# A change to a kernel

A Trainium2 kernel in Tile for eight cores. Each change is traced through the code before it is run; then its result is given, and at the end why.

## The inputs

From the reference program:

~~~python
D_MODEL = 2048
BATCH = 1
SEQ = 256
DEPTH = 1
RWKV_WIDTH = 1024
RWKV_HEAD_DIM = 64
RWKV_HEADS = RWKV_WIDTH // RWKV_HEAD_DIM
DECAY_LORA = 64
ICLR_LORA = 64
GN_EPS = 64e-5
MOBA_WIDTH = 1024
MOBA_HEAD_DIM = 64
MOBA_HEADS = MOBA_WIDTH // MOBA_HEAD_DIM
MOBA_BLOCK = 256
MOBA_TOPK = 3
QUERY_CHUNK = 16
RMS_EPS = 1e-6
NEG_INF = -1e30
IN_SPLITS = (RWKV_WIDTH, RWKV_WIDTH, RWKV_WIDTH, RWKV_WIDTH, DECAY_LORA, ICLR_LORA,
             MOBA_WIDTH, MOBA_WIDTH, MOBA_WIDTH, MOBA_WIDTH, D_MODEL, D_MODEL)
IN_COLS = 4 * RWKV_WIDTH + DECAY_LORA + ICLR_LORA + 4 * MOBA_WIDTH + 2 * D_MODEL
kernel_name = "hybrid_rwkv7_moba_gated_block"
_first_inputs = setup_float32
_narrow_inputs = setup_float32
~~~

The reference program's inputs, by name, type and shape, before any split over the cores:

~~~text
x: bfloat16 [1, 256, 2048]
norm_w: bfloat16 [1, 2048]
w_in: bfloat16 [1, 2048, 12416]
mu_r: bfloat16 [1, 1024]
mu_k: bfloat16 [1, 1024]
mu_v: bfloat16 [1, 1024]
mu_w: bfloat16 [1, 64]
mu_a: bfloat16 [1, 64]
w0: bfloat16 [1, 1024]
w_decay_up: bfloat16 [1, 64, 1024]
a0: bfloat16 [1, 1024]
w_iclr_up: bfloat16 [1, 64, 1024]
k_k: bfloat16 [1, 1024]
k_a: bfloat16 [1, 1024]
r_k: bfloat16 [1, 1024]
gn_w: bfloat16 [1, 1024]
gn_b: bfloat16 [1, 1024]
q_norm_w: bfloat16 [1, 64]
k_norm_w: bfloat16 [1, 64]
w_proj_rwkv: bfloat16 [1, 1024, 2048]
w_proj_moba: bfloat16 [1, 1024, 2048]
w_out: bfloat16 [1, 2048, 2048]
~~~

## The kernel

This version passes the check below.

~~~python
import contextlib
import numpy as np
import ml_dtypes
import concourse.bass as bass
import concourse.tile as tile
from concourse import mybir
from concourse.libnrt import (PhysicalAddress, get_dma_mask_from_physical, logical_to_physical_core_id)
ALL8 = ("core_a", "core_b", "hbm")
BF = mybir.dt.bfloat16
F32 = mybir.dt.float32
I32 = mybir.dt.int32
U16 = mybir.dt.uint16
AL = mybir.AluOpType
AF = mybir.ActivationFunctionType
AX = mybir.AxisListType
T = 256
KT = 16
CDEC = float(np.exp(-0.5))
def input_shard_spec():
    spec = {}
    for n in ("mu_r", "mu_k", "mu_v", "w0", "a0", "k_k", "k_a", "r_k", "gn_w", "gn_b"):
        spec[n] = (None, ALL8)
    for n in ("w_decay_up", "w_iclr_up", "w_proj_rwkv", "w_proj_moba", "w_out"):
        spec[n] = (None, None, ALL8)
    return spec
def _consts():
    i = np.arange(128)
    blk = (i[:, None] // 64) == (i[None, :] // 64)
    eye = np.eye(128)
    ii = i % 64
    j = np.arange(64)
    low = (j[None, :] < ii[:, None]) * 1.0
    upp = (j[None, :] > ii[:, None]) * 1.0
    c = [
        eye,
        eye - blk / 64.0,
        blk * 1.0,
        low, upp, low, upp,
        (j[None, :] == ii[:, None]) * 1.0,
        np.zeros((128, 64)),
        (i[:, None] < i[None, :]) * 1.0,
        (i[:, None] <= i[None, :]) * 1.0,
        (i[:, None] <= i[None, :]) * 1.0,
        np.where(i[None, :] > i[:, None], -1e30, 0.0),
    ]
    return np.concatenate(c, axis=1).astype(ml_dtypes.bfloat16)
def kernel(tc, ins, outs):
    nc = tc.nc
    out = outs[0]
    V, S, G, P = nc.vector, nc.scalar, nc.gpsimd, nc.tensor
    pid = nc.sync.partition_id()
    x = ins["x"][0]
    win = ins["w_in"][0].rearrange("(kt p) n -> p kt n", p=128)
    cdram = nc.inline_tensor(_consts(), name="kconsts")
    with (
        tc.sbuf_pool(name="sb", bufs=1) as sb,
        tc.sbuf_pool(name="lv", bufs=3) as lv,
        tc.psum_pool(name="ps", bufs=1) as ps,
    ):
        def st(shape, dt, name):
            return sb.tile(shape, dt, name=name)
        def pmm(shape, name, dt=F32):
            return ps.tile(shape, dt, name=name, tag="mm", bufs=2)
        def pc(shape, name, dt=F32):
            return ps.tile(shape, dt, name=name, tag="c", bufs=2)
        def pt(shape, name, dt=F32):
            return ps.tile(shape, dt, name=name, tag="t", bufs=2)
        yb_loc = st([128, T], BF, "yb_loc")
        yb_all = st([128, 8, T], BF, "yb_all")
        ya_loc = [st([128, 128], BF, f"ya_loc{h}") for h in range(2)]
        ya_all = [st([128, 8, 128], BF, f"ya_all{h}") for h in range(2)]
        m_loc = [st([128, n, 128], BF, f"m_loc{i}") for i, n in enumerate((2, 1, 1))]
        m_all = [st([128, 8, n, 128], BF, f"m_all{i}") for i, n in enumerate((2, 1, 1))]
        o_pieces = {(c, a): (st([128, n], BF, f"o_loc{c}{a}"), st([128, 8, n], BF, f"o_all{c}{a}"))
                    for c, a, n in ((0, 0, 256), (1, 0, 256))}
        shared = [yb_all, *ya_all, *m_all, *(p[1] for p in o_pieces.values())]
        with tc.collective(
            replica_groups=[list(range(8))], shared_outs=[t[:] for t in shared], sems=8
        ) as cc:
            sem_of = dict(zip([id(t) for t in shared], cc.sems))
            def gather(dst, src, pat):
                sem = sem_of[id(dst)]
                inc = cc.remote_dma_broadcast_einops(dst[:], src[:], remote_sem=sem, repeat=pat)
                cc.wait_inc(sem, inc, acquire=[dst[:]])
            warm = st([128, 8], F32, "warm")
            V.memset(warm[:], 0.0)
            zer = st([128, 384], BF, "zer")
            V.memset(zer[:], 0.0)
            rowsA = st([16, 128], BF, "rowsA")
            rowsB = st([8, 128], BF, "rowsB")
            V.memset(rowsB[:], 0.0)
            rowsC = st([8, 128], BF, "rowsC")
            V.memset(rowsC[:], 0.0)
            xs = st([128, 2, 2048], BF, "xs")
            ident = st([128, 128], BF, "ident")
            cst = st([128, 9, 128], BF, "cst")
            cent, ones_b, causal, eye64 = cst[:, 0], cst[:, 1], cst[:, 8], cst[:, 4, 0:64]
            upper, blk64 = cst[:, 5:8].bitcast(U16), cst[:, 2:4].bitcast(U16)
            wup = st([128, 128], BF, "wup")
            early = ("w0", "a0", "mu_l", "mu_k", "k_k", "k_a")
            late = ("mu_r", "r_k", "mu_v", "gn_w", "gn_b", "q_norm_w", "k_norm_w")
            def vrow(eng, n):
                t, i = (rowsB, early.index(n)) if n in early else (rowsC, late.index(n))
                if n in ("q_norm_w", "k_norm_w"):
                    eng.dma_start(out=t[i:i + 1, :].rearrange("p (a b) -> p a b", a=2),
                                  in_=ins[n][0:1, :].unsqueeze(1).broadcast_to([1, 2, 64]))
                elif n == "mu_l":
                    eng.dma_start(out=t[i:i + 1, 0:64], in_=ins["mu_w"][0:1, :])
                    eng.dma_start(out=t[i:i + 1, 64:128], in_=ins["mu_a"][0:1, :])
                else:
                    eng.dma_start(out=t[i:i + 1, :], in_=ins[n][0:1, :])
            def wload(name, base, width, dyn=True, cut=1):
                t = st([128, KT, width], BF, name)
                for i in range(cut):
                    ks = slice(i * KT // cut, (i + 1) * KT // cut)
                    src = win[:, ks, bass.ds(pid * width + base, width)] if dyn else win[:, ks, base:base + width]
                    nc.sync.dma_start(out=t[:, ks], in_=src)
                return t
            S.dma_start(out=rowsA[:], in_=ins["norm_w"][0].rearrange("(a b) -> a b", b=128))
            S.dma_start(out=ident[:], in_=cdram[:, 0:128])
            S.activation(out=warm[:], in_=warm[:], func=AF.Exp)
            for h in range(2):
                for tt in range(2):
                    nc.sync.dma_start(out=xs[:, tt, h * 1024:(h + 1) * 1024],
                                      in_=x[tt * 128:(tt + 1) * 128, h * 1024:(h + 1) * 1024])
            vrow(S, "mu_l")
            for n in ("w0", "a0"):
                vrow(G, n)
            G.dma_start(out=wup[0:64, :], in_=ins["w_decay_up"][0])
            G.dma_start(out=wup[64:128, :], in_=ins["w_iclr_up"][0])
            w_l = st([128, KT, 128], BF, "w_l")
            for h in range(2):
                ks = slice(8 * h, 8 * h + 8)
                nc.sync.dma_start(out=w_l[:, ks], in_=win[:, ks, 4096:4224])
                for n in (("mu_k", "k_k", "k_a"), ())[h]:
                    vrow(nc.sync, n)
            w_k = wload("w_k", 1024, 128, cut=4)
            for n in ("mu_r", "r_k"):
                vrow(nc.sync, n)
            cview = cdram[:, 128:1280].rearrange("p (a b) -> p a b", b=128)
            nc.sync.dma_start(out=cst[:, 0:2], in_=cview[:, 0:2])
            w_gb = st([128, KT, 256], BF, "w_gb")
            for h in range(2):
                ks = slice(8 * h, 8 * h + 8)
                nc.sync.dma_start(out=w_gb[:, ks], in_=win[:, ks, bass.ds(pid * 256 + 10368, 256)])
                for n in (("mu_v", "gn_w"), ("gn_b",))[h]:
                    vrow(nc.sync, n)
            nc.sync.dma_start(out=cst[:, 2:5], in_=cview[:, 2:5])
            for n in ("q_norm_w", "k_norm_w"):
                vrow(nc.sync, n)
            w_r = wload("w_r", 0, 128)
            nc.sync.dma_start(out=cst[:, 5:9], in_=cview[:, 5:9])
            w_v = wload("w_v", 2048, 128)
            w_q = wload("w_q", 4224, 128)
            w_kq = wload("w_kq", 5248, 128)
            w_za = wload("w_za", 3072, 128)
            w_zb = wload("w_zb", 7296, 128)
            w_vq = wload("w_vq", 6272, 128)
            w_ga = wload("w_ga", 8320, 256)
            w_m = st([128, 8, 256], BF, "w_m")
            nc.sync.dma_start(out=w_m[:], in_=ins["w_proj_moba"][0].rearrange("(kt p) n -> p kt n", p=128))
            w_r2 = st([128, 8, 256], BF, "w_r2")
            nc.sync.dma_start(out=w_r2[:], in_=ins["w_proj_rwkv"][0].rearrange("(kt p) n -> p kt n", p=128))
            w_o = st([128, KT, 256], BF, "w_o")
            xo = st([128, 2, 256], BF, "xo")
            def load_wo(h, eng):
                ks = slice(8 * h, 8 * h + 8)
                eng.memset(w_o[0:1, 8 * h, 0:1], 0.0)
                nc.sync.dma_start(out=w_o[:, ks],
                                  in_=ins["w_out"][0].rearrange("(kt p) n -> p kt n", p=128)[:, ks])
            nhalf = st([128, 8], F32, "nhalf")
            V.memset(nhalf[:], -0.5)
            PE, DVE, ACT, POOL = (mybir.EngineType.PE, mybir.EngineType.DVE, mybir.EngineType.Activation,
                                  mybir.EngineType.Pool)
            order = contextlib.ExitStack()
            order.enter_context(tc.manual_schedule(engines={PE, DVE, ACT}))
            head = contextlib.ExitStack()
            head.enter_context(tc.manual_schedule(engines={POOL}))
            X = ps.tile([128, 3, 2, 64], F32, name="X", tag="X", bufs=1)
            for _ in range(11):
                P.matmul(X[:].rearrange("p a b c -> p (a b c)"), lhsT=zer[:, 0:128], rhs=zer[:], start=True,
                         stop=False, skip_group_check=True)
            ones = st([128, 128], F32, "ones")
            G.memset(ones[:], 1.0)
            one = st([128, T], F32, "one")
            G.memset(one[:], 1.0)
            cs = st([128, T + 1], F32, "cs")
            G.memset(cs[:, 0:1], 0.0)
            ss = st([128, 2, 3], F32, "ss")
            G.memset(ss[:, 0, 2:3], 0.0)
            sqj = st([128, 2, 1024], BF, "sqj")
            def sumsq(eng, tt, piece, lo_, hi_, eps=0.0):
                sl = xs[:, tt, lo_:hi_]
                acc_ = ss[:, tt, piece:piece + 1]
                if eng is S:
                    S.activation(out=sqj[:, 0, 0:hi_ - lo_], in_=sl, func=AF.Square, scale=2048 ** -0.5, accum_out=acc_)
                else:
                    V.tensor_tensor_reduce(out=sqj[:, 1, 0:hi_ - lo_], in0=sl, in1=sl, scale=1.0 / 2048, scalar=eps,
                                           op0=AL.mult, op1=AL.add, accum_out=acc_)
            def rsqrt_pool(src, n, scale, eps, name):
                v = st([128, n], F32, f"{name}_v")
                V.tensor_scalar(out=v[:], in0=src, scalar1=scale, scalar2=eps, op0=AL.mult, op1=AL.add)
                r = st([128, n], F32, f"{name}_r")
                G.tensor_tensor(out=r[:], in0=v[:], in1=nhalf[:, 0:n], op=AL.pow)
                return r
            sumsq(V, 0, 0, 0, 1024, 1e-6)
            sumsq(S, 1, 0, 0, 1024)
            vpsA = pc([128, 16], "vpsA", BF)
            P.transpose(out=vpsA[:], in_=rowsA[:], identity=ident[0:16, 0:16])
            gv = st([128, 16], F32, "gv")
            V.tensor_copy(out=gv[:], in_=vpsA[:])
            hT = [None] * KT
            def pz(shape, name, dt=F32):
                return ps.tile(shape, dt, name=name, tag="Z", bufs=1)
            TPS = (pc, pmm, pt, pt, pc, pz, pc, pt)
            def transposed(q, eng, between=None):
                tp = TPS[q]([128, 2, T], f"tp{q}", BF)
                for tt in range(2):
                    for j in range(2):
                        kt = q * 2 + j
                        P.transpose(out=tp[:, j, tt * 128:(tt + 1) * 128], in_=xs[:, tt, kt * 128:(kt + 1) * 128],
                                    identity=ident[:])
                ht = st([128, 2, T], BF, f"hT{q}")
                if eng is S:
                    for j in range(2):
                        S.activation(out=ht[:, j], in_=tp[:, j], func=AF.Copy,
                                     scale=gv[:, 2 * q + j:2 * q + j + 1])
                        if between and not j:
                            between()
                else:
                    for j in range(2):
                        V.tensor_scalar(out=ht[:, j], in0=tp[:, j], scalar1=gv[:, 2 * q + j:2 * q + j + 1],
                                        scalar2=None, op0=AL.mult)
                hT[2 * q:2 * q + 2] = [ht[:, 0], ht[:, 1]]
            sumsq(S, 0, 1, 1024, 2048)
            sumsq(S, 1, 1, 1024, 1536)
            transposed(0, V)
            sumsq(V, 1, 2, 1536, 2048, 1e-6)
            for q, eng in ((1, V), (2, V), (3, S), (4, V)):
                transposed(q, eng)
            vx = st([128, 2], F32, "vx")
            G.tensor_tensor(out=vx[:], in0=ss[:, :, 0], in1=ss[:, :, 2], op=AL.add)
            G.tensor_tensor(out=vx[:], in0=vx[:], in1=ss[:, :, 1], op=AL.add)
            rstd = st([128, 2], F32, "rstd")
            G.tensor_tensor(out=rstd[:], in0=vx[:], in1=nhalf[:, 0:2], op=AL.pow)
            dgs = [st([128, 128], F32, f"dg{tt}") for tt in range(2)]
            transposed(5, S, lambda: S.activation(out=dgs[0][:], in_=ident[:], func=AF.Copy, scale=rstd[:, 0:1]))
            V.tensor_scalar(out=dgs[1][:], in0=ident[:], scalar1=rstd[:, 1:2], scalar2=None, op0=AL.mult)
            transposed(6, S)
            def proj(w, name, c0=0, alloc=pmm):
                acc = alloc([128, T], name)
                for kt in range(KT):
                    P.matmul(acc[:], lhsT=w[:, kt, c0:c0 + 128], rhs=hT[kt], start=kt == 0, stop=kt == KT - 1)
                    yield
                return acc
            def proj_tok(w, name):
                acc = pmm([128, 2, 128], name)
                for kt in range(KT):
                    for tt in range(2):
                        P.matmul(acc[:, tt], lhsT=hT[kt][:, tt * 128:(tt + 1) * 128], rhs=w[:, kt],
                                 start=kt + tt == 0, stop=kt == KT - 1, skip_group_check=True)
                    yield
                return acc
            def scaled(acc, name):
                p = st([128, T], F32, f"p_{name}")
                V.tensor_tensor(out=p[:], in0=acc[:], in1=rB[:], op=AL.mult)
                return p
            def shifted(acc, dst, name, omu, mu):
                p = scaled(acc, name)
                V.tensor_scalar(out=dst[:], in0=p[:], scalar1=omu, scalar2=None, op0=AL.mult)
                V.scalar_tensor_tensor(out=dst[:, 1:T], in0=p[:, 0:T - 1], scalar=mu, in1=dst[:, 1:T],
                                       op0=AL.mult, op1=AL.add)
            def advance(gen, n):
                for _ in range(n):
                    next(gen)
            def finished(gen):
                while True:
                    try:
                        next(gen)
                    except StopIteration as e:
                        return e.value
            thb = st([128, 2, T], F32, "th_gb")
            tha = st([128, 2, T], F32, "th_ga")
            waiting = []
            def flush(n=-1):
                while waiting and n:
                    waiting.pop(0)()
                    n -= 1
            def do_gb(cg):
                acc = yield from proj(w_gb, f"acc_gb{cg}", cg * 128)
                def evacuate():
                    p = scaled(acc, f"gb{cg}")
                    S.activation(out=thb[:, cg], in_=p[:], func=AF.Tanh, scale=0.5)
                waiting.append(evacuate)
            def do_ga(c):
                cl = slice(c * 128, (c + 1) * 128)
                acc = pmm([128, 2, 128], f"acc_ga{c}")
                for kt in range(KT):
                    for cg in range(2):
                        P.matmul(acc[:, cg], lhsT=w_ga[:, kt, cg * 128:(cg + 1) * 128], rhs=hT[kt][:, cl],
                                 start=kt + cg == 0, stop=kt == KT - 1, skip_group_check=True)
                    yield
                def evacuate():
                    p = st([128, 2, 128], F32, f"p_ga{c}")
                    V.tensor_tensor(out=p[:], in0=acc[:], in1=rB[:, cl].unsqueeze(1).broadcast_to([128, 2, 128]),
                                    op=AL.mult)
                    S.activation(out=tha[:, :, cl], in_=p[:], func=AF.Tanh, scale=0.5)
                waiting.append(evacuate)
            rS, rk = st([128, T], F32, "rS"), st([128, T], BF, "rk")
            qkw = st([128, 1], F32, "qkw")
            def do_r():
                acc = yield from proj(w_r, "acc_r")
                shifted(acc, rS, "rS", om["mu_r"][:], col["mu_r"])
                V.tensor_tensor(out=RA[:, :, 1], in0=rS[:].rearrange("p (c t) -> p c t", c=2), in1=Ei[:, :, 1:129],
                                op=AL.mult)
                V.scalar_tensor_tensor(out=rk[:], in0=rS[:], scalar=col["r_k"], in1=k2[:], op0=AL.mult, op1=AL.mult)
            vS = st([128, T], BF, "vS")
            def do_v():
                acc = yield from proj(w_v, "acc_v")
                shifted(acc, vS, "vS", om["mu_v"][:], col["mu_v"])
            raws = {}
            caus3 = st([128, 3, 128], BF, "caus3")
            def do_tok(nm, w):
                acc = (yield from proj_tok(w, f"acc_{nm}"))[:].rearrange("p a (h d) -> p (a h) d", h=2)
                if nm == "q":
                    raws[nm] = st([128, 4, 64], F32, f"raw_{nm}")
                    S.copy(out=raws[nm][:], in_=acc)
                else:
                    raws[nm] = acc
            zs = st([128, T], F32, "zs")
            def do_za():
                acc = yield from proj(w_za, "acc_za")
                p = []
                def evacuate():
                    p.append(scaled(acc, "za"))
                def gate():
                    thz = st([128, T], F32, "thz")
                    S.activation(out=thz[:], in_=p[0][:], func=AF.Tanh, scale=0.5)
                    V.scalar_tensor_tensor(out=zs[:], in0=thz[:], scalar=1.0, in1=p[0][:], op0=AL.add, op1=AL.mult)
                waiting.extend((evacuate, gate))
            def do_vq():
                acc = yield from proj_tok(w_vq, "vacc")
                def evacuate():
                    for tt in range(2):
                        S.activation(out=vB[:, tt].rearrange("p (h e) -> p h e", h=2)[:, :, 0:64],
                                     in_=acc[:, tt].rearrange("p (h d) -> p h d", h=2), func=AF.Copy,
                                     scale=rstd[:, tt:tt + 1])
                waiting.append(evacuate)
            zsb = st([128, T], F32, "zsb")
            def px(shape, name):
                return ps.tile(shape, F32, name=name, tag="X", bufs=1)
            def do_zb():
                acc = yield from proj(w_zb, "acc_zb", alloc=px)
                p = []
                def evacuate():
                    p.append(scaled(acc, "zb"))
                def gate():
                    thzb = st([128, T], F32, "thzb")
                    S.activation(out=thzb[:], in_=p[0][:], func=AF.Tanh, scale=0.5)
                    V.scalar_tensor_tensor(out=zsb[:], in0=thzb[:], scalar=1.0, in1=p[0][:], op0=AL.add,
                                           op1=AL.mult)
                waiting.extend((evacuate, gate))
            jobs = [("gb0", do_gb(0)), ("gb1", do_gb(1)), ("r", do_r()), ("v", do_v()), ("q", do_tok("q", w_q)),
                    ("k", do_tok("k", w_kq)), ("za", do_za()), ("zb", do_zb()), ("vq", do_vq()), ("ga0", do_ga(0)), ("ga1", do_ga(1))]
            left = {}
            def fill(n):
                while n and jobs:
                    nm, gen = jobs[0]
                    next(gen)
                    n -= 1
                    left[nm] = left.get(nm, KT) - 1
                    if not left[nm]:
                        finished(gen)
                        jobs.pop(0)
            def need(name):
                while any(nm == name for nm, _ in jobs):
                    finished(jobs.pop(0)[1])
            def idle(n):
                for _ in range(n):
                    P.matmul(X[:].rearrange("p a b c -> p (a b c)"), lhsT=zer[:, 0:128], rhs=zer[:], start=False,
                             stop=False, skip_group_check=True)
            def columns_pe(rows, n):
                vps = (pc, pt)[n]([128, 8], f"vps{n}", BF)
                P.transpose(out=vps[:], in_=rows[:], identity=ident[0:8, 0:8])
                return vps
            def columns(vps, n):
                vec = st([128, 8], F32, f"vec{n}")
                V.tensor_copy(out=vec[:], in_=vps[:])
                return vec
            gl = proj(w_l, "acc_l")
            advance(gl, 6)
            transposed(7, V)
            advance(gl, 2)
            vps0 = columns_pe(rowsB, 0)
            rps = pt([128, T], "rps")
            for tt in range(2):
                P.matmul(rps[:, tt * 128:(tt + 1) * 128], lhsT=ones[:], rhs=dgs[tt][:], start=True, stop=True)
            rB = st([128, T], F32, "rB")
            S.copy(out=rB[:], in_=rps[:])
            advance(gl, 4)
            vec = columns(vps0, 0)
            col = {n: vec[:, i:i + 1] for i, n in enumerate(early)}
            om = {}
            def one_minus(*ns):
                for n in ns:
                    om[n] = st([128, 1], F32, f"om_{n}")
                    G.tensor_scalar(out=om[n][:], in0=col[n], scalar1=-1.0, scalar2=1.0, op0=AL.mult, op1=AL.add)
            one_minus("mu_l")
            hw = st([128, 2], F32, "hw")
            G.tensor_scalar(out=hw[:], in0=vec[:, 0:2], scalar1=0.5, scalar2=None, op0=AL.mult)
            one_minus("mu_k")
            kkh = st([128, 1], F32, "kkh")
            G.tensor_scalar(out=kkh[:], in0=col["k_k"], scalar1=-0.5, scalar2=None, op0=AL.mult)
            ka = st([128, 2], F32, "ka")
            G.tensor_scalar(out=ka[:, 0:1], in0=col["k_a"], scalar1=0.5, scalar2=None, op0=AL.mult)
            G.tensor_scalar(out=ka[:, 1:2], in0=col["k_a"], scalar1=-0.5, scalar2=1.0, op0=AL.mult, op1=AL.add)
            NA0 = [st([128, 2, 2, 64], BF, f"NA0{h}") for h in range(2)]
            for h in range(2):
                G.memset(NA0[h][:], 0.0)
            acc = finished(gl)
            xl = st([128, T], F32, "xl")
            shifted(acc, xl, "xl", om["mu_l"][:], col["mu_l"])
            xwa = st([128, T], BF, "xwa")
            S.activation(out=xwa[0:64], in_=xl[0:64], func=AF.Tanh)
            V.tensor_copy(out=xwa[64:128], in_=xl[64:128])
            acc = finished(proj(w_k, "acc_k"))
            ups = pc([128, T], "ups")
            P.matmul(ups[:], lhsT=wup[0:64, :], rhs=xwa[0:64, :], start=True, stop=True)
            aps_ = pc([128, T], "aps_")
            P.matmul(aps_[:], lhsT=wup[64:128, :], rhs=xwa[64:128, :], start=True, stop=True)
            tu = st([128, T], F32, "tu")
            S.activation(out=tu[:], in_=ups[:], func=AF.Tanh, scale=0.5, bias=hw[:, 0:1])
            ta = st([128, T], F32, "ta")
            S.activation(out=ta[:], in_=aps_[:], func=AF.Tanh, scale=0.5, bias=hw[:, 1:2])
            kf = st([128, T], F32, "kf")
            G.tensor_scalar(out=kf[:], in0=ta[:], scalar1=ka[:, 0:1], scalar2=ka[:, 1:2], op0=AL.mult, op1=AL.add)
            M0 = [[st([128, 3, 128], BF, f"M0{c}{h}") for h in range(2)] for c in range(2)]
            for h in range(2):
                for c in range(2):
                    G.memset(M0[c][h][:], 0.0)
            kS = st([128, T], F32, "kS")
            shifted(acc, kS, "kS", om["mu_k"][:], col["mu_k"])
            ksq = st([128, T], BF, "ksq")
            S.activation(out=ksq[:], in_=kS[:], func=AF.Square, scale=col["k_k"])
            V.tensor_tensor_scan(out=cs[:, 1:T + 1], data0=one[:], data1=tu[:], initial=0.0, op0=AL.add, op1=AL.add)
            refs = st([128, 5], F32, "refs")
            V.tensor_scalar(out=refs[:, 0:2], in0=cs[:, 64:193:128], scalar1=CDEC / 2, scalar2=None, op0=AL.mult)
            V.tensor_scalar(out=refs[:, 2:4], in0=cs[:, 64:193:128], scalar1=-CDEC / 2, scalar2=None, op0=AL.mult)
            Ei = st([128, 2, 129], F32, "Ei")
            En = st([128, 2, 128], F32, "En")
            def e_pos(c):
                S.activation(out=Ei[:, c], in_=cs[:, c * 128:c * 128 + 129], func=AF.Exp, scale=-CDEC / 2,
                             bias=refs[:, c:c + 1])
            def e_neg(c):
                S.activation(out=En[:, c], in_=cs[:, c * 128 + 1:c * 128 + 129], func=AF.Exp, scale=CDEC / 2,
                             bias=refs[:, 2 + c:3 + c])
            e_pos(0)
            e_pos(1)
            e_neg(0)
            e_neg(1)
            b2 = st([128, T], F32, "b2")
            V.scalar_tensor_tensor(out=b2[:], in0=ta[:], scalar=1.0, in1=kS[:], op0=AL.add, op1=AL.mult)
            N21 = st([128, 2, 2, 128], BF, "N21")
            ZfP = st([128, 2, 2, 128], BF, "ZfP")
            Gs = [st([128, 3, 2, 64], BF, f"Gs{i}") for i in range(2)]
            U = st([128, 3, 2, 64], BF, "U")
            BtP, KtP = st([128, 2, 2, 128], BF, "BtP"), st([128, 2, 2, 128], BF, "KtP")
            knP = st([128, 2, T], BF, "knP")
            vB = st([128, 2, 384], BF, "vB")
            for t in (N21, BtP, KtP, ZfP, *Gs, U, knP, vB, *(p[1] for p in o_pieces.values())):
                G.memset(t[:], 0.0)
            kss = pc([128, 2, 2], "kss")
            idle(3)
            fill(8)
            for c in range(2):
                P.matmul(kss[:, c], lhsT=ksq[:, c * 128:(c + 1) * 128], rhs=ones_b[:, ::64], start=True, stop=True)
            kmx = st([128, 4], F32, "kmx")
            V.tensor_scalar(out=kmx[:], in0=kss[:].rearrange("p a b -> p (a b)"), scalar1=1e-24, scalar2=None,
                            op0=AL.max)
            rec = st([128, 4, 64], BF, "rec")
            V.reciprocal(out=kmx[:], in_=kmx[:])
            V.tensor_copy(out=rec[:], in_=kmx[:].unsqueeze(2).broadcast_to([128, 4, 64]))
            RA = st([128, 2, 2, 128], BF, "RA")
            V.scalar_tensor_tensor(out=RA[:, :, 0], in0=kS[:].rearrange("p (c t) -> p c t", c=2), scalar=col["k_k"],
                                   in1=Ei[:, :, 0:128], op0=AL.mult, op1=AL.mult)
            fill(7)
            rbc = pc([128, 2, 128], "rbc")
            for c in range(2):
                P.matmul(rbc[:, c], lhsT=rec[:, 2 * c:2 * c + 2].rearrange("p a b -> p (a b)"), rhs=ident[:], start=True,
                         stop=True)
            fill(2)
            P.matmul(X[:, 2], lhsT=RA[:, 1, 0], rhs=ident[:], start=False, stop=False, skip_group_check=True)
            b3 = st([128, 2, 128], F32, "b3")
            V.scalar_tensor_tensor(out=b3[:], in0=b2[:].rearrange("p (c t) -> p c t", c=2), scalar=kkh[:], in1=rbc[:],
                                   op0=AL.mult, op1=AL.mult)
            Bt = st([128, 2, 128], BF, "Bt")
            V.tensor_tensor(out=Bt[:], in0=b3[:], in1=En[:], op=AL.mult)
            flush()
            fill(10)
            lo, hi = slice(0, 64), slice(64, 128)
            for h in range(2):
                hs = slice(h * 64, h * 64 + 64)
                pN = pt([64, 2, 64], f"pN{h}")
                pA = pc([128, 2, 2, 64], f"pA{h}")
                for c in range(2):
                    for bs in (lo, hi):
                        P.matmul(pA[bs, c, 0], lhsT=RA[hs, c, 0, bs], rhs=Bt[hs, c, bs], start=True, stop=True)
                        P.matmul(pA[bs, c, 1], lhsT=Bt[hs, c, bs], rhs=RA[hs, c, 0, bs], start=True, stop=True)
                    P.matmul(pN[:, c], lhsT=Bt[hs, c, lo], rhs=RA[hs, c, 0, hi], start=True, stop=True)
                V.copy_predicated(out=NA0[h][:], mask=blk64.rearrange("p c (k j) -> p c k j", k=2), data=pA[:])
                S.copy(out=N21[lo, h, :, hi], in_=pN[:])
            fill(4)
            vpsC = columns_pe(rowsC, 1)
            Zp = ps.tile([128, 2, 2, 64], F32, name="Zp", tag="Z", bufs=1)
            Z1 = st([128, 2, 2, 64], BF, "Z1")
            for h in range(2):
                V.tensor_tensor(out=Z1[:, h], in0=NA0[h][:, :, 1], in1=eye64.unsqueeze(1).broadcast_to([128, 2, 64]),
                                op=AL.add)
            vecC = columns(vpsC, 1)
            col.update({n: vecC[:, i:i + 1] for i, n in enumerate(late)})
            one_minus("mu_r", "mu_v")
            G.tensor_tensor(out=qkw[:], in0=col["q_norm_w"], in1=col["k_norm_w"], op=AL.mult)
            S.activation(out=refs[:, 4:5], in_=refs[:, 1:2], func=AF.Exp, scale=-1.0, bias=refs[:, 0:1])
            head.close()
            k2 = st([128, T], F32, "k2")
            Kt = st([128, 2, 128], BF, "Kt")
            NA = NA0
            Zs = Z1
            for lev in range(6):
                nx = [None, None]
                sqs = []
                fill((0, 2, 2, 2, 2, 3)[lev])
                if lev < 5:
                    k = 2 if lev < 4 else 1
                    for h in range(2):
                        sq = pc([128, 2, 2, 64], f"sq{lev}{h}")
                        sqs.append(sq)
                        nx[h] = lv.tile([128, 2, 2, 64], BF, name=f"NA{lev + 1}_{h}", tag=f"NA{h}")
                        for c in range(2):
                            for bs in (lo, hi):
                                P.matmul(sq[bs, c, 0], lhsT=NA[h][bs, c, 1], rhs=NA[h][bs, c, 0], start=True, stop=True)
                                if k == 2:
                                    P.matmul(sq[bs, c, 1], lhsT=NA[h][bs, c, 0], rhs=NA[h][bs, c, 1], start=True,
                                             stop=True)
                if lev == 0:
                    P.matmul(Zp[:], lhsT=ident[:], rhs=Z1[:], start=True, stop=False, skip_group_check=True)
                else:
                    for h in range(2):
                        for c in range(2):
                            for bs in (lo, hi):
                                P.matmul(Zp[bs, h, c], lhsT=NA[h][bs, c, 0], rhs=Zs[bs, h, c], start=False,
                                         stop=lev == 5, skip_group_check=True)
                if lev < 5:
                    S.copy(out=nx[0][:, :, 0:k], in_=sqs[0][:, :, 0:k])
                    V.tensor_copy(out=nx[1][:, :, 0:k], in_=sqs[1][:, :, 0:k])
                if 0 < lev < 5:
                    Zs = lv.tile([128, 2, 2, 64], BF, name=f"Zs{lev}", tag="Zs")
                    S.copy(out=Zs[:], in_=Zp[:])
                if lev == 1:
                    V.tensor_tensor(out=k2[:], in0=kf[:], in1=kS[:], op=AL.mult)
                if lev == 2:
                    V.tensor_tensor(out=Kt[:], in0=k2[:].rearrange("p (c t) -> p c t", c=2), in1=En[:], op=AL.mult)
                    for padded, t in ((BtP, Bt), (KtP, Kt)):
                        for h in range(2):
                            hs = slice(h * 64, h * 64 + 64)
                            G.tensor_copy(out=padded[hs, h], in_=t[hs])
                NA = nx
            for bs in (lo, hi):
                S.copy(out=ZfP[bs, :, :, bs], in_=Zp[bs])
            flush()
            need("r")
            fill(4)
            tkp = pt([128, 2, 128], "tkp", BF)
            P.transpose(out=tkp[:, 0], in_=Bt[:, 0], identity=ident[:])
            P.transpose(out=tkp[:, 1], in_=Kt[:, 0], identity=ident[:])
            tok = st([128, 2, 128], BF, "tok")
            S.copy(out=tok[:], in_=tkp[:])
            fill(11)
            for c in range(2):
                pps = [pt([128, 3, 128], f"pp{c}{h}") for h in range(2)]
                for h in range(2):
                    P.matmul(pps[h][:, 0:2], lhsT=KtP[:, h, c], rhs=RA[:, c], start=True, stop=True)
                    P.matmul(pps[h][:, 2], lhsT=BtP[:, h, c], rhs=RA[:, c, 1], start=True, stop=True)
                for h in range(2):
                    V.copy_predicated(out=M0[c][h][:], mask=upper, data=pps[h][:])
                fill(8)
            need("v")
            fill(2)
            vcp = pt([128, 2, 128], "vcp")
            for c in range(2):
                P.matmul(vcp[:, c], lhsT=vS[:, c * 128:(c + 1) * 128], rhs=cent, start=True, stop=True)
            Vc = st([128, 2, 128], BF, "Vc")
            S.copy(out=Vc[:], in_=vcp[:])
            Up = ps.tile([128, 3, 2, 64], F32, name="Up", tag="Z", bufs=1)
            P.matmul(Up[:].rearrange("p a b c -> p (a b c)"), lhsT=zer[:, 0:128], rhs=zer[:], start=True, stop=False,
                     skip_group_check=True)
            fill(2)
            bps = pt([128, T], "bps")
            P.matmul(bps[:], lhsT=ones_b, rhs=rk[:], start=True, stop=True)
            bon = st([128, T], F32, "bon")
            V.tensor_tensor(out=bon[:], in0=bps[:], in1=vS[:], op=AL.mult)
            fill(1)
            need("q")
            for c in range(2):
                for h in range(2):
                    P.matmul(X[:, c, h], lhsT=M0[c][h][:, 0], rhs=Vc[:, c, h * 64:h * 64 + 64], start=False,
                             stop=False, skip_group_check=True)
            epr = st([128, 2], F32, "epr")
            V.tensor_scalar(out=epr[:], in0=vx[:], scalar1=1e-6, scalar2=None, op0=AL.mult)
            def qk_rms(nm, ms):
                V.scalar_tensor_tensor(out=ms[:].rearrange("p (t h) -> p t h", t=2),
                                       in0=ms[:].rearrange("p (t h) -> p t h", t=2), scalar=1.0 / 64,
                                       in1=epr[:].unsqueeze(2).broadcast_to([128, 2, 2]), op0=AL.mult, op1=AL.add)
                rr = st([128, 4], F32, f"rr_{nm}")
                G.tensor_tensor(out=rr[:], in0=ms[:], in1=nhalf[:, 0:4], op=AL.pow)
                return rr
            def qk_norm(nm, rr):
                nt = st([128, 4, 64], BF, f"nt_{nm}")
                V.tensor_tensor(out=nt[:], in0=raws[nm][:, :],
                                in1=rr[:].unsqueeze(2).broadcast_to([128, 4, 64]), op=AL.mult)
                return nt
            rw_q = raws["q"][:]
            sq_q = st([128, 4, 64], F32, "sq_q")
            ms_q = st([128, 4], F32, "ms_q")
            V.tensor_tensor(out=sq_q[:], in0=rw_q, in1=rw_q, op=AL.mult)
            V.tensor_reduce(out=ms_q[:], in_=sq_q[:], axis=AX.X, op=AL.add)
            rr_q = qk_rms("q", ms_q)
            def evac(dst, src, bs):
                S.copy(out=dst[bs], in_=src[bs])
            for b, bs in enumerate((lo, hi)):
                evac(Gs[b], X, bs)
                fill(6)
                for h in range(2):
                    P.matmul(Up[:, 0, h], lhsT=ZfP[:, h, 0], rhs=Gs[b][:, 0, h], start=False, stop=True,
                             skip_group_check=True)
                for h in range(2):
                    P.matmul(Up[:, 1:3, h], lhsT=ZfP[:, h, 1], rhs=Gs[b][:, 1:3, h], start=False, stop=bs is lo,
                             skip_group_check=True)
                evac(U, Up, bs)
                fill(6)
                if bs is lo:
                    for h in range(2):
                        P.matmul(X[:, 0, h], lhsT=N21[:, h, 0], rhs=U[:, 0, h], start=False, stop=True,
                                 skip_group_check=True)
                    for h in range(2):
                        P.matmul(X[:, 1:3, h], lhsT=N21[:, h, 1], rhs=U[:, 1:3, h], start=False, stop=True,
                                 skip_group_check=True)
            need("k")
            ms_k = st([128, 4], F32, "ms_k")
            sq_k = st([128, 64], BF, "sq_k")
            def k_squares(*idx):
                for i in idx:
                    S.activation(out=sq_k[:], in_=raws["k"][:, i], func=AF.Square,
                                 accum_out=ms_k[:, i:i + 1])
            w1p = pc([128, 128], "w1p", BF)
            P.transpose(out=w1p[:], in_=U[:, 2].rearrange("p a b -> p (a b)"), identity=ident[:])
            W1T = st([128, 128], BF, "W1T")
            k_squares(0, 1)
            S.copy(out=W1T[:], in_=w1p[:])
            k_squares(2, 3)
            spm = pc([128, 128], "spm")
            P.matmul(spm[:], lhsT=tok[:, 1], rhs=Vc[:, 0], start=True, stop=False)
            P.matmul(spm[:], lhsT=tok[:, 0], rhs=U[:, 0], start=False, stop=True)
            nt_q = qk_norm("q", rr_q)
            Sbd = st([128, 128], BF, "Sbd")
            V.scalar_tensor_tensor(out=Sbd[:], in0=spm[:], scalar=refs[:, 4:5], in1=ones_b, op0=AL.mult, op1=AL.mult)
            rr_k = qk_rms("k", ms_k)
            fill(5)
            P.matmul(Up[:, 1], lhsT=W1T[:], rhs=Sbd[:], start=False, stop=True, skip_group_check=True)
            U1 = st([128, 2, 64], BF, "U1")
            V.tensor_copy(out=U1[:], in_=Up[:, 1])
            Us = [U[:, 0], U1[:]]
            def Ymm(c):
                Y = pc([128, 2, 64], f"Y{c}")
                if c:
                    P.matmul(Y[:], lhsT=RA[:, 1, 1], rhs=Sbd[:], start=True, stop=False, skip_group_check=True)
                for h in range(2):
                    hs = slice(h * 64, h * 64 + 64)
                    P.matmul(Y[:, h], lhsT=M0[c][h][:, 1], rhs=Vc[:, c, hs], start=c == 0, stop=False,
                             skip_group_check=True)
                    P.matmul(Y[:, h], lhsT=M0[c][h][:, 2], rhs=Us[c][:, h], start=False, stop=True,
                             skip_group_check=True)
                ysq = st([128, 64], BF, f"ysq{c}")
                yss = st([128, 2], F32, f"yss{c}")
                for h in range(2):
                    S.activation(out=ysq[:], in_=Y[:, h], func=AF.Square, accum_out=yss[:, h:h + 1])
                return Y, rsqrt_pool(yss[:], 2, 1.0 / 64, 64e-5, f"yr{c}")
            def Ynorm(c, Y, yr):
                yn = st([128, 2, 64], BF, f"yn{c}")
                V.tensor_tensor(out=yn[:], in0=Y[:], in1=yr[:].unsqueeze(2).broadcast_to([128, 2, 64]), op=AL.mult)
                return yn
            def ya_out(c, ytp):
                cl = slice(c * 128, (c + 1) * 128)
                y1 = st([128, 128], F32, f"y1{c}")
                S.activation(out=y1[:], in_=ytp[:], func=AF.Identity, scale=col["gn_w"], bias=col["gn_b"])
                G.tensor_tensor(out=y1[:], in0=y1[:], in1=bon[:, cl], op=AL.add)
                G.tensor_tensor(out=ya_loc[c][:], in0=y1[:], in1=zs[:, cl], op=AL.mult)
                gather(ya_all[c], ya_loc[c], "R p f -> S p R f")
            G.memset(caus3[:, 1], 0.0)
            G.tensor_copy(out=caus3[:, 0], in_=causal)
            G.tensor_copy(out=caus3[:, 2], in_=causal)
            Y0 = Ymm(0)
            fill(5)
            nt_k = qk_norm("k", rr_k)
            Y1 = Ymm(1)
            yn = [Ynorm(0, *Y0)]
            tps = []
            for nm, nt in (("q", nt_q), ("k", nt_k)):
                tp_ = pt([128, 2, 128], f"tp_{nm}", BF)
                for tt in range(2):
                    P.transpose(out=tp_[:, tt], in_=nt[:, 2 * tt:2 * tt + 2].rearrange("p a b -> p (a b)"),
                                identity=ident[:])
                tps.append(tp_)
                if nm == "q":
                    need("za")
                    fill(4)
                    flush(1)
            qn = st([128, T], BF, "qn")
            S.activation(out=qn[:], in_=tps[0][:].rearrange("p a b -> p (a b)"), func=AF.Copy, scale=qkw[:])
            for h in range(2):
                hs = slice(h * 64, h * 64 + 64)
                V.tensor_copy(out=knP[hs, h], in_=tps[1][hs].rearrange("p a b -> p (a b)"))
            yn.append(Ynorm(1, *Y1))
            flush(1)
            fill(7)
            sps = []
            for h in range(2):
                sp = pt([128, 384], f"sp{h}")
                P.matmul(sp[:], lhsT=ident[:], rhs=caus3[:].rearrange("p a b -> p (a b)"), start=True, stop=False,
                         skip_group_check=True)
                sps.append(sp)
            ytps = [pc([128, 128], f"ytp{c}", BF) for c in range(2)]
            for c in range(2):
                P.transpose(out=ytps[c][:], in_=yn[c][:].rearrange("p a b -> p (a b)"), identity=ident[:])
            for c in range(2):
                ya_out(c, ytps[c])
            load_wo(0, G)
            for h in range(2):
                sp = sps[h]
                P.matmul(sp[:, 0:128], lhsT=qn[:, 0:128], rhs=knP[:, h, 0:128], start=False, stop=False,
                         skip_group_check=True)
                P.matmul(sp[:, 128:384], lhsT=qn[:, 128:256], rhs=knP[:, h], start=False, stop=True,
                         skip_group_check=True)
            pes, sms = [], []
            for h in range(2):
                sp = sps[h]
                mx = st([128, 2], F32, f"mx{h}")
                V.reduce_max(out=mx[:, 0:1], in_=sp[:, 0:128], axis=AX.X)
                V.reduce_max(out=mx[:, 1:2], in_=sp[:, 128:384], axis=AX.X)
                nm_ = st([128, 2], F32, f"nm{h}")
                V.tensor_scalar(out=nm_[:], in0=mx[:], scalar1=-0.125, scalar2=None, op0=AL.mult)
                pe = st([128, 384], BF, f"pe{h}")
                sm = st([128, 2], F32, f"sm{h}")
                S.activation(out=pe[:, 0:128], in_=sp[:, 0:128], func=AF.Exp, scale=0.125, bias=nm_[:, 0:1],
                             accum_out=sm[:, 0:1])
                S.activation(out=pe[:, 128:384], in_=sp[:, 128:384], func=AF.Exp, scale=0.125, bias=nm_[:, 1:2],
                             accum_out=sm[:, 1:2])
                pes.append(pe)
                sms.append(sm)
            need("zb")
            flush(1)
            for h in range(2):
                pe = pes[h]
                rc = st([128, 2], F32, f"rc{h}")
                V.reciprocal(out=rc[:], in_=sms[h][:])
                V.tensor_scalar(out=pe[:, 0:128], in0=pe[:, 0:128], scalar1=rc[:, 0:1], scalar2=None, op0=AL.mult)
                V.tensor_scalar(out=pe[:, 128:384], in0=pe[:, 128:384], scalar1=rc[:, 1:2], scalar2=None, op0=AL.mult)
            flush(1)
            fill(18)
            PTs = st([128, 2, 3, 128], BF, "PTs")
            for h in range(2):
                ptp = pt([128, 3, 128], f"ptp{h}", BF)
                for j in range(3):
                    P.transpose(out=ptp[:, j], in_=pes[h][:, j * 128:(j + 1) * 128], identity=ident[:])
                V.tensor_copy(out=PTs[:, h], in_=ptp[:])
                fill((4, 5)[h])
            flush()
            oP = pt([128, T], "oP")
            for h in range(2):
                hs = slice(h * 128, h * 128 + 128)
                P.matmul(oP[:], lhsT=vB[:, 0, hs], rhs=PTs[:, h, 0:2], start=h == 0, stop=False,
                         skip_group_check=True)
                P.matmul(oP[:, 128:256], lhsT=vB[:, 1, hs], rhs=PTs[:, h, 2], start=False, stop=h == 1,
                         skip_group_check=True)
            V.tensor_tensor(out=yb_loc[:], in0=oP[:], in1=zsb[:], op=AL.mult)
            gather(yb_all, yb_loc, "R p f -> S p R f")
            load_wo(1, V)
            nc.sync.dma_start(out=xo[:], in_=x[:, bass.ds(pid * 256, 256)].rearrange("(tt p) f -> p tt f", p=128))
            need("ga0")
            flush()
            fill(10)
            for c in range(2):
                cl = slice(c * 128, (c + 1) * 128)
                pa = pt([128, 2, 128], f"pa{c}")
                tA = st([128, 2, 128], F32, f"tA{c}")
                def pa_mm(cg):
                    for r in range(8):
                        P.matmul(pa[:, cg], lhsT=w_r2[:, r, cg * 128:(cg + 1) * 128], rhs=ya_all[c][:, r],
                                 start=r == 0, stop=r == 7)
                def pb_mm(cg):
                    pb = pc([128, 128], f"pb{c}{cg}")
                    for r in range(8):
                        P.matmul(pb[:], lhsT=w_m[:, r, cg * 128:(cg + 1) * 128], rhs=yb_all[:, r, cl],
                                 start=r == 0, stop=r == 7)
                    return pb
                def merge(cg, pb, dst):
                    tB = st([128, 128], F32, f"tB{c}{cg}")
                    V.scalar_tensor_tensor(out=tB[:], in0=thb[:, cg, cl], scalar=1.0, in1=pb[:], op0=AL.add,
                                           op1=AL.mult)
                    V.tensor_tensor(out=dst, in0=tA[:, cg], in1=tB[:], op=AL.add)
                for cg in range(2):
                    pa_mm(cg)
                V.scalar_tensor_tensor(out=tA[:], in0=tha[:, :, cl], scalar=1.0, in1=pa[:], op0=AL.add, op1=AL.mult)
                for cg in range(2):
                    merge(cg, pb_mm(cg), m_loc[0][:, cg] if c == 0 else m_loc[1 + cg][:, 0])
                    if c or cg:
                        i = c * (1 + cg)
                        gather(m_all[i], m_loc[i], "R p a f -> S p R a f")
                if c == 0:
                    need("ga1")
                    flush()
            for c in range(2):
                po = pmm([128, 256], f"po{c}")
                for cg in range(2):
                    for r in range(8):
                        P.matmul(po[:], lhsT=m_all[0][:, r, cg] if c == 0 else m_all[1 + cg][:, r, 0],
                                 rhs=w_o[:, 2 * r + cg], start=r + cg == 0, stop=r == 7 and cg == 1)
                ol, oa = o_pieces[c, 0]
                V.scalar_tensor_tensor(out=ol[:], in0=po[:], scalar=0.25, in1=xo[:, c], op0=AL.mult, op1=AL.add)
            order.close()
            for c in range(2):
                ol, oa = o_pieces[c, 0]
                sem = sem_of[id(oa)]
                for arm in tc.SwitchCoreId([POOL], n=128):
                    me = arm.logical % 8
                    phys = [logical_to_physical_core_id(arm.logical - me + r, 0) for r in range(8)]
                    masks = [get_dma_mask_from_physical(p, phys[0]) for p in phys]
                    to = PhysicalAddress.from_phys(phys[0])
                    cc.remote_dma(oa[:, me], ol[:], remote_sem=sem, pid=to.pnc, routing_id=to.rid,
                                  dma_engine_mask=masks[me])
                    if me == 0:
                        cc.wait_inc(sem, sum(bin(m).count("1") for m in masks), acquire=[oa[:]])
                nc.sync.dma_start(out=out[0, c * 128:(c + 1) * 128, :].rearrange("p (r f) -> p r f", r=8),
                                  in_=oa[:])
~~~

## The check

Each version is built for the chip and then run in the instruction-level simulator with its race detector on. The run must end, and the outputs must be finite and agree with the reference within bounds. A version can fail by a data race, a semaphore race, a deadlock, NaN or inf, wrong values, a read of memory that it has not written, or a refusal by the build. The simulator fills memory that was never written with NaN and refuses most reads of bytes that still belong to an earlier tile. Tile gives a tile its slot at its first write; tiles of one tag take their slots in the order in which the code first writes them, while other ready work may be reordered; a deadlock over slots is found when the kernel is built.

## Change 1, to the kernel above

~~~diff
--- before.py
+++ after.py
@@ -433,13 +433,16 @@
             ta = st([128, T], F32, "ta")
             S.activation(out=ta[:], in_=aps_[:], func=AF.Tanh, scale=0.5, bias=hw[:, 1:2])
             kf = st([128, T], F32, "kf")
+            b2 = st([128, T], F32, "b2")
+            G.tensor_scalar(out=b2[:], in0=ta[:], scalar1=1.0, scalar2=None, op0=AL.add)
+            M0 = [[st([128, 3, 128], BF, f"M0{c}{h}") for h in range(2)] for c in range(2)]
+            kS = st([128, T], F32, "kS")
+            shifted(acc, kS, "kS", om["mu_k"][:], col["mu_k"])
+            G.tensor_tensor(out=b2[:], in0=b2[:], in1=kS[:], op=AL.mult)
             G.tensor_scalar(out=kf[:], in0=ta[:], scalar1=ka[:, 0:1], scalar2=ka[:, 1:2], op0=AL.mult, op1=AL.add)
-            M0 = [[st([128, 3, 128], BF, f"M0{c}{h}") for h in range(2)] for c in range(2)]
             for h in range(2):
                 for c in range(2):
                     G.memset(M0[c][h][:], 0.0)
-            kS = st([128, T], F32, "kS")
-            shifted(acc, kS, "kS", om["mu_k"][:], col["mu_k"])
             ksq = st([128, T], BF, "ksq")
             S.activation(out=ksq[:], in_=kS[:], func=AF.Square, scale=col["k_k"])
             V.tensor_tensor_scan(out=cs[:, 1:T + 1], data0=one[:], data1=tu[:], initial=0.0, op0=AL.add, op1=AL.add)
@@ -458,8 +461,6 @@
             e_pos(1)
             e_neg(0)
             e_neg(1)
-            b2 = st([128, T], F32, "b2")
-            V.scalar_tensor_tensor(out=b2[:], in0=ta[:], scalar=1.0, in1=kS[:], op0=AL.add, op1=AL.mult)
             N21 = st([128, 2, 2, 128], BF, "N21")
             ZfP = st([128, 2, 2, 128], BF, "ZfP")
             Gs = [st([128, 3, 2, 64], BF, f"Gs{i}") for i in range(2)]
@@ -483,20 +484,19 @@
             RA = st([128, 2, 2, 128], BF, "RA")
             V.scalar_tensor_tensor(out=RA[:, :, 0], in0=kS[:].rearrange("p (c t) -> p c t", c=2), scalar=col["k_k"],
                                    in1=Ei[:, :, 0:128], op0=AL.mult, op1=AL.mult)
-            fill(7)
+            b3 = st([128, 2, 128], F32, "b3")
+            V.tensor_tensor(out=b3[:], in0=b2[:].rearrange("p (c t) -> p c t", c=2), in1=En[:], op=AL.mult)
+            fill(5)
             rbc = pc([128, 2, 128], "rbc")
             for c in range(2):
                 P.matmul(rbc[:, c], lhsT=rec[:, 2 * c:2 * c + 2].rearrange("p a b -> p (a b)"), rhs=ident[:], start=True,
                          stop=True)
-            fill(2)
+            fill(3)
             P.matmul(X[:, 2], lhsT=RA[:, 1, 0], rhs=ident[:], start=False, stop=False, skip_group_check=True)
-            b3 = st([128, 2, 128], F32, "b3")
-            V.scalar_tensor_tensor(out=b3[:], in0=b2[:].rearrange("p (c t) -> p c t", c=2), scalar=kkh[:], in1=rbc[:],
-                                   op0=AL.mult, op1=AL.mult)
             Bt = st([128, 2, 128], BF, "Bt")
-            V.tensor_tensor(out=Bt[:], in0=b3[:], in1=En[:], op=AL.mult)
+            V.scalar_tensor_tensor(out=Bt[:], in0=b3[:], scalar=kkh[:], in1=rbc[:], op0=AL.mult, op1=AL.mult)
             flush()
-            fill(10)
+            fill(7)
             lo, hi = slice(0, 64), slice(64, 128)
             for h in range(2):
                 hs = slice(h * 64, h * 64 + 64)
@@ -509,7 +509,7 @@
                     P.matmul(pN[:, c], lhsT=Bt[hs, c, lo], rhs=RA[hs, c, 0, hi], start=True, stop=True)
                 V.copy_predicated(out=NA0[h][:], mask=blk64.rearrange("p c (k j) -> p c k j", k=2), data=pA[:])
                 S.copy(out=N21[lo, h, :, hi], in_=pN[:])
-            fill(4)
+            fill(6)
             vpsC = columns_pe(rowsC, 1)
             Zp = ps.tile([128, 2, 2, 64], F32, name="Zp", tag="Z", bufs=1)
             Z1 = st([128, 2, 2, 64], BF, "Z1")
~~~

### Trace

1. The hunks in order.
 - Hunk 1: `b2` is created earlier and written on `G` by `tensor_scalar` (`ta`+1). `shifted(... kS ...)` moves above `kf`. A `G.tensor_tensor` multiplies `b2` by `kS` in place. `kf` and the `M0` memsets then come later on Pool.
 - Hunk 2: the Vector `b2` line goes.
 - Hunk 3: `b3` becomes `b2*En` before `rbc`, and `Bt` becomes `b3*kkh*rbc` (PSUM tag "c"). The fills change from 7, 2, 10 to 5, 3, 7.
 - Hunk 4: `fill(4)` becomes `fill(6)`.

2. Operands of the new Pool lines. `G.tensor_scalar(out=b2[:], in0=ta[:], scalar1=1.0, ...)` reads `ta`, which `st([128, T], F32, "ta")` places in SBUF. `G.tensor_tensor(out=b2[:], in0=b2[:], in1=kS[:], op=AL.mult)` reads `b2` and `kS`, both F32 SBUF tiles of [128,256]. Does anything on Pool touch PSUM, which the Trainium skill forbids to GpSimd? The PSUM side is `aps_`, read by the ScalarE Tanh, and `acc`, read inside `scaled` by `V.tensor_tensor`. Neither reaches Pool, so the operands are legal.

3. Is the in-place `b2` ordered on Pool? The skill's GPSIMD page warns that consecutive Pool instructions are no barrier between cores. Here the second instruction reads the same partitions the first wrote, so each core reads what it wrote itself. Tile also records the RAW on `b2` and supplies any needed wait. The input and output of the multiply are the same elements, so there is no partial overlap.

4. Does the moved `shifted` see the right `acc`? The last assignment before it is `acc = finished(proj(w_k, "acc_k"))`, and nothing between the old and new places rebinds `acc`. `om["mu_k"]` is made by `one_minus("mu_k")` further up, and `col["mu_k"]` by `columns`. `b2` is written before its read, and `M0` is still bound before its memset loop. All names exist.

5. Can Pool's fixed order form a cycle? Inside `head`, Pool now runs: add on `ta`, multiply waiting on Vector's `kS`, `kf`, four `M0` memsets, then the memsets of `N21` ... `o_pieces`. Vector reaches `kS` after `xl`, the `xwa` copy and `scaled`. Those need `acc_k`, `rB` and earlier Pool results (`om_mu_l`, `om_mu_k`). None needs `kf`, `M0` or a later memset. ScalarE's `ta` needs `hw`, an earlier Pool result. So the multiply always becomes ready.

6. Who waits on the delayed Pool work? `kf` is read by Vector in `lev == 1`. `M0` is first merged by `copy_predicated(out=M0[c][h][:] ...)` after the level loop, `N21` first by `S.copy(out=N21[lo, h, :, hi] ...)`, and `BtP` in `lev == 2` on Pool. Each is behind the writer in program order, and Tile tracks the RAW or WAW. No Pool instruction ahead of them waits on these readers. Only lateness can result.

7. Vector's new `b3`: `in0=b2[:].rearrange("p (c t) -> p c t", c=2)` is [128,2,128], as are `En` and `b3`. `En` is written by `e_neg(0)` and `e_neg(1)`, both before this line, halves c=0 and c=1, 128 columns each. `b2` comes from Pool after `kS`, which Vector issued earlier. Every byte is written first.

8. Vector's new `Bt`: `in0=b3[:]` is SBUF, `kkh[:]` is a [128,1] F32 scalar, `in1=rbc[:]` is PSUM F32. The Trainium skill allows one PSUM tensor input per VectorE instruction, and there is just one. The product is (b2·En)·kkh·rbc against (b2·kkh·rbc)·En, equal up to rounding. Could the intermediate overflow? The middle reference leaves about 64 tokens each way. Each adds at most 2·CDEC/2 ≈ 0.61 to the exponent, so `En` stays below about e^39 ≈ 9e16, far inside fp32 range. The sign through `kkh` = -0.5·k_k is kept.

9. PSUM tag "c", two slots: `ups`, `aps_`, `kss`, `rbc`, `pA0`, `pA1`. `kss` takes the slot of `ups`, `rbc` that of `aps_`, `pA0` that of `kss`, `pA1` that of `rbc`. The last reader of `rbc` is now `Bt` in place of `b3`. `pA` matmuls read `Bt`, so they already follow it. No first write has changed order, and no slot cycle appears.

10. The fills, which move PE work. `left` counts 16 per job. First `fill(8)`: gb0 at 8. New `fill(5)`: 13. New `fill(3)`: 16, so `left` reaches 0, `finished(gen)` runs past the last yield and appends `evacuate`. Then `flush()` evacuates gb0 with all of kt=0..15 issued. The old sum was 17, one gb1 step further. Is exactly 16 one short? The 16th `next` goes from 1 to 0 and the pop follows in the same trip, so it is enough.

11. Onward: `fill(7)` puts gb1 at 7 and `fill(6)` at 13 (old 11 and 15). The level fills 0, 2, 2, 2, 2, 3 add 11, a total of 24: gb1 ends after 3 of them, r stands at 8 (old 10). The `flush()` after the loop evacuates gb1, then `need("r")` completes r either way. From there both versions have v at 0, so later fills are identical.

12. Tag "mm", two slots: `tp1`, `acc_l`, `acc_k`, `acc_gb0`, `acc_gb1`, `acc_r`, `acc_v`. `acc_gb0` takes the slot of `acc_l`, read for `xl`. `acc_gb1` opens in the new `fill(7)` on the slot of `acc_k`, read for `kS`. `acc_r` opens inside the level loop on gb0's slot, which `flush()` has emptied on Vector. `acc_v` opens after gb1's evacuation. Each release is earlier in program order, so PE can wait without a cycle.

13. `P.matmul(X[:, 2], lhsT=RA[:, 1, 0], ...)` stays after `RA` and before `evac(Gs[b], X, bs)`. `X` was zeroed by the opening matmuls, and only `do_zb`, much later, retakes tag "X". Space is unchanged, since `b2` and `b3` keep their shapes.

14. Weighing: no fault is found on any schedule. The riskiest new access is Pool's `G.tensor_tensor` on `b2` and `kS`, feeding Vector's `b3`. It is closed by `shifted(acc, kS, ...)` standing just above it, with Tile's dependencies on `kS` and `b2`. The exact 16-step fill also closes. The forecast is a pass.

Verdict before the run: it passes the check (chance of passing: 95 in 100).

### Result

The version passed the check.

## Why change 1 passed

A near version deadlocked:

~~~text
concourse.bass_interp.DeadlockException: Deadlock detected!
Tile acc_r_594 (needed by I-595, InstMatmult from kernel.py::253) is waiting for a slot of tag 'mm' of pool 'ps' (bufs=2); all of that tag's slots are held by acc_gb0_442, acc_gb1_476.
If the tiles on a line above must be live at the same time, raise bufs= for their tag or give some of them another tag.
Core 0, ins I-598, InstMatmult from kernel.py::541 deadlocked waiting for instruction I-595, InstMatmult from kernel.py::253 to start in instruction I-598
Core 0, ins I-599, InstMatmult from kernel.py::543 deadlocked waiting for instruction I-598, InstMatmult from kernel.py::541 to start in instruction I-599
[cut]
~~~

From that version to this one:

~~~diff
--- before.py
+++ after.py
@@ -492,10 +492,10 @@
                 P.matmul(rbc[:, c], lhsT=rec[:, 2 * c:2 * c + 2].rearrange("p a b -> p (a b)"), rhs=ident[:], start=True,
                          stop=True)
-            fill(2)
+            fill(3)
             P.matmul(X[:, 2], lhsT=RA[:, 1, 0], rhs=ident[:], start=False, stop=False, skip_group_check=True)
             Bt = st([128, 2, 128], BF, "Bt")
             V.scalar_tensor_tensor(out=Bt[:], in0=b3[:], scalar=kkh[:], in1=rbc[:], op0=AL.mult, op1=AL.mult)
             flush()
-            fill(8)
+            fill(7)
             lo, hi = slice(0, 64), slice(64, 128)
             for h in range(2):
~~~

The tight place is tag 'mm' with `bufs=2` and the PE filler counts. `acc_gb0` leaves its slot only after Vector has run the read in its queued `evacuate`, which a `flush()` writes. This version gives gb0 8 + 5 + 3 = 16 steps, so it ends just before the `flush()` after `Bt`, which writes its evacuation there. gb1 then gets 7 + 6 = 13 steps and 3 more in the levels (2 at `lev == 1`, 1 at `lev == 2`). The other `lev == 2` step opens `acc_r`, in a slot already emptied.

The near version has `fill(2)` there, so gb0 stands at 15 and that `flush()` finds nothing. Its `fill(8)` gives gb0 the last step and gb1 7, so gb1's schedule is the same and `acc_r` again opens at `lev == 2`. Now gb0's evacuation waits for the `flush()` after the loop. Under `manual_schedule` PE stops at `acc_r`, its later level matmuls stand behind it, and Vector and ScalarE need those before the evacuation.

The message shows the slot and PE's part of this, and the rest follows from the code: `acc_r_594` waits on 'mm', held by `acc_gb0_442` and `acc_gb1_476`, and I-598 waits for I-595. The rule, from code and message: a tile's release must precede, in the written engine order, whatever the third tile of a two-slot tag holds up.

On a chip. No chip run of this version is shown, and a pass in the simulator leaves that open.

The trace in hindsight. The forecast was right. Steps 10 to 12 decided it. Step 10 counts 8, 13, 16 and tests "Is exactly 16 one short?"; step 11 gives gb1 13 and its end after 3 level steps; step 12 puts `acc_r` on gb0's slot, emptied by `flush()`. The trace did not say what 15 would cause, and step 14 ranks the `b2` multiply above the fill, though the near run shows the fill to be the narrow margin. The pass settles, for the simulator, the doubts over `b2`, `b3` and the new Pool order.

To carry over. When filler counts move in a fixed engine order, recount which job has ended at each `flush()`, and check that the release of one of the earlier tiles precedes, in the written engine order, whatever the third tile of a two-slot tag holds up.
